# Relative-position bias setup split between the Vector and GpSimd engines, with the ready signals around it and the step order of the third norm

A Trainium2 kernel in raw Bass, reviewed for correctness before it was run.

## The reference

~~~python
import math
import jax
import jax.numpy as jnp
from jax import lax
import numpy as np
D_MODEL = 2048
BATCH = 1
SEQ = 256
DEPTH = 2
CHUNK = 64
Q_BLOCK = 128
N_MEM = 256
MAX_OFFSET = 4096
H_A = 4
DK_A = 64
DV_A = 2 * DK_A
H_B = 6
D_B = 128
FORGET_BIAS_CENTRE = 2.0
H_C = 6
Q_LORA = 512
KV_LORA = 256
D_NOPE = 64
D_ROPE = 32
DV_C = 128
ROPE_THETA = 10000.0
D_MIX = H_A * DV_A + H_B * D_B + H_C * DV_C
SPLIT_SIZES = (H_A * 2 * DK_A, H_A * 2 * DK_A, H_A * DV_A,
               H_B * D_B, H_B * D_B, H_B * D_B, H_B,
               Q_LORA, KV_LORA, D_ROPE)
D_IN = 2 * H_A * 2 * DK_A + H_A * DV_A + 3 * H_B * D_B + H_B + Q_LORA + KV_LORA + D_ROPE
N_BUCKETS = 32
MAX_DISTANCE = 512
H_X = 4
D_X = 128
D_FF = 4096
CONV_W = 3
EPS = 1e-6
NEG_INF = -1e30
kernel_name = "hymba_style_diff_fox_mla_streaming_trunk"
def _split_points():
    pts, acc = [], 0
    for s in SPLIT_SIZES[:-1]:
        acc += s
        pts.append(acc)
    return pts
def rms(x):
    xf = x.astype(jnp.float32)
    return (xf * lax.rsqrt(jnp.mean(xf * xf, axis=-1, keepdims=True) + EPS)).astype(x.dtype)
def rmsnorm(x, g):
    return rms(x) * g.astype(x.dtype)
def rope_angles(positions, dtype):
    inv = ROPE_THETA ** (-jnp.arange(0, D_ROPE, 2, dtype=jnp.float32) / D_ROPE)
    ang = positions.astype(jnp.float32)[..., None] * inv
    return jnp.cos(ang).astype(dtype), jnp.sin(ang).astype(dtype)
def apply_rope(t, cos, sin):
    t1, t2 = t[..., :D_ROPE // 2], t[..., D_ROPE // 2:]
    return jnp.concatenate([t1 * cos - t2 * sin, t2 * cos + t1 * sin], axis=-1)
def t5_bucket(rel):
    half = N_BUCKETS // 2
    max_exact = half // 2
    ret = jnp.where(rel > 0, half, 0)
    n = jnp.abs(rel)
    nf = jnp.maximum(n, 1).astype(jnp.float32)
    large = max_exact + (jnp.log(nf / max_exact) / math.log(MAX_DISTANCE / max_exact)
                         * (half - max_exact)).astype(jnp.int32)
    large = jnp.minimum(large, half - 1)
    return ret + jnp.where(n < max_exact, n, large)
def to_blocks(t):
    b, s = t.shape[0], t.shape[1]
    t = t.reshape((b, s // Q_BLOCK, Q_BLOCK) + t.shape[2:])
    return jnp.moveaxis(t, 1, 0)
def from_blocks(t):
    t = jnp.moveaxis(t, 0, 1)
    return t.reshape((t.shape[0], t.shape[1] * t.shape[2]) + t.shape[3:])
def hybrid_mixer(h, positions, rel_bias, w_in, b_forget, lam, lam_init,
                 q_norm, kv_norm, w_uq, w_ukv, head_norm, w_out):
    B, S, _ = h.shape
    f32 = jnp.float32
    qa, ka, va, qb, kb, vb, fb, cq, ckv, kr = jnp.split(h @ w_in, _split_points(), axis=-1)
    qa = qa.reshape(B, S, H_A, 2, DK_A)
    ka = ka.reshape(B, S, H_A, 2, DK_A)
    va = va.reshape(B, S, H_A, DV_A)
    lam = lam.astype(f32)
    lam_val = jnp.exp(jnp.sum(lam[0] * lam[1])) - jnp.exp(jnp.sum(lam[2] * lam[3])) + lam_init
    qb = qb.reshape(B, S, H_B, D_B)
    kb = kb.reshape(B, S, H_B, D_B)
    vb = vb.reshape(B, S, H_B, D_B)
    log_f = jax.nn.log_sigmoid(fb.astype(f32) + b_forget.astype(f32))
    cum_f = jnp.cumsum(log_f, axis=1)
    cum_f_k = jnp.transpose(cum_f, (0, 2, 1))
    cq = rmsnorm(cq, q_norm)
    ckv = rmsnorm(ckv, kv_norm)
    qc = (cq @ w_uq).reshape(B, S, H_C, D_NOPE + D_ROPE)
    kvc = (ckv @ w_ukv).reshape(B, S, H_C, D_NOPE + DV_C)
    qn, qr = qc[..., :D_NOPE], qc[..., D_NOPE:]
    kn, vc = kvc[..., :D_NOPE], kvc[..., D_NOPE:]
    cos, sin = rope_angles(positions, h.dtype)
    qr = apply_rope(qr, cos[:, :, None], sin[:, :, None])
    kr = apply_rope(kr, cos, sin)
    k_idx = jnp.arange(S)
    def attend_block(args):
        blk, qa_b, qb_b, fq_b, qn_b, qr_b, pq_b = args
        q_idx = blk * Q_BLOCK + jnp.arange(Q_BLOCK)
        chunk_ok = (k_idx[None, :] // CHUNK) <= (q_idx[:, None] // CHUNK)
        frame_ok = k_idx[None, :] <= q_idx[:, None]
        bucket = t5_bucket(positions[:, None, :] - pq_b[:, :, None])
        bias = jnp.moveaxis(rel_bias[bucket], -1, 1)[:, :, None].astype(f32)
        s_a = jnp.einsum('bqhmd,bkhmd->bhmqk', qa_b, ka).astype(f32) * DK_A ** -0.5 + bias
        p_a = jax.nn.softmax(jnp.where(chunk_ok, s_a, NEG_INF), axis=-1)
        p_a = p_a[:, :, 0] - lam_val * p_a[:, :, 1]
        o_a = jnp.einsum('bhqk,bkhd->bqhd', p_a.astype(va.dtype), va)
        s_b = (jnp.einsum('bqhd,bkhd->bhqk', qb_b, kb).astype(f32) * D_B ** -0.5
               + jnp.transpose(fq_b, (0, 2, 1))[..., None] - cum_f_k[:, :, None, :])
        p_b = jax.nn.softmax(jnp.where(frame_ok, s_b, NEG_INF), axis=-1)
        o_b = jnp.einsum('bhqk,bkhd->bqhd', p_b.astype(vb.dtype), vb)
        s_c = (jnp.einsum('bqhd,bkhd->bhqk', qn_b, kn)
               + jnp.einsum('bqhr,bkr->bhqk', qr_b, kr)).astype(f32) * (D_NOPE + D_ROPE) ** -0.5
        p_c = jax.nn.softmax(jnp.where(chunk_ok, s_c, NEG_INF), axis=-1)
        o_c = jnp.einsum('bhqk,bkhd->bqhd', p_c.astype(vc.dtype), vc)
        return o_a, o_b, o_c
    n_blk = S // Q_BLOCK
    o_a, o_b, o_c = lax.map(attend_block, (jnp.arange(n_blk), to_blocks(qa), to_blocks(qb),
                                           to_blocks(cum_f), to_blocks(qn), to_blocks(qr),
                                           to_blocks(positions)))
    o_a = rms(from_blocks(o_a)) * (1.0 - lam_init)
    o_b = rms(from_blocks(o_b))
    o_c = rms(from_blocks(o_c))
    o = jnp.concatenate([o_a.reshape(B, S, -1), o_b.reshape(B, S, -1), o_c.reshape(B, S, -1)],
                        axis=-1) * head_norm.astype(h.dtype)
    return o @ w_out
def memory_xattn(h, mem_n, wq, wkv, wo):
    B, S, _ = h.shape
    q = (h @ wq).reshape(B, S, H_X, D_X)
    k, v = jnp.split(mem_n @ wkv, 2, axis=-1)
    k = k.reshape(B, N_MEM, H_X, D_X)
    v = v.reshape(B, N_MEM, H_X, D_X)
    s = jnp.einsum('bqhd,bkhd->bhqk', q, k).astype(jnp.float32) * D_X ** -0.5
    p = jax.nn.softmax(s, axis=-1)
    o = jnp.einsum('bhqk,bkhd->bqhd', p.astype(v.dtype), v).reshape(B, S, H_X * D_X)
    return o @ wo
def conv_ffn(h, w_up, conv_w, conv_b, w_down):
    S = h.shape[1]
    u = h @ w_up
    up = jnp.pad(u, ((0, 0), (CONV_W - 1, 0), (0, 0)))
    c = conv_b.astype(h.dtype)
    for tap in range(CONV_W):
        c = c + up[:, tap:tap + S] * conv_w[tap]
    gate, val = jnp.split(c, 2, axis=-1)
    return (jax.nn.gelu(gate, approximate=True) * val) @ w_down
def setup_inputs(seed: int = 0) -> dict:
    key = jax.random.key(seed)
    ks = jax.random.split(key, 22)
    f32 = jnp.float32
    def nrm(k, shape, scale):
        return jax.random.normal(k, shape, f32) * scale
    def gain(k, shape):
        return 1.0 + 0.05 * jax.random.normal(k, shape, f32)
    x = nrm(ks[0], (BATCH, SEQ, D_MODEL), 1.0)
    mem = nrm(ks[1], (BATCH, N_MEM, D_MODEL), 1.0)
    offset = jax.random.randint(ks[2], (BATCH, 1), 0, MAX_OFFSET, dtype=jnp.int32)
    positions = offset + jnp.arange(SEQ, dtype=jnp.int32)[None, :]
    rel_bias = nrm(ks[3], (N_BUCKETS, H_A), 0.5)
    w_in = nrm(ks[4], (DEPTH, D_MODEL, D_IN), D_MODEL ** -0.5)
    b_forget = FORGET_BIAS_CENTRE + 0.5 * jax.random.normal(ks[5], (DEPTH, H_B), f32)
    lam = nrm(ks[6], (DEPTH, 4, DK_A), 0.1)
    q_norm = gain(ks[7], (DEPTH, Q_LORA))
    kv_norm = gain(ks[8], (DEPTH, KV_LORA))
    w_uq = nrm(ks[9], (DEPTH, Q_LORA, H_C * (D_NOPE + D_ROPE)), Q_LORA ** -0.5)
    w_ukv = nrm(ks[10], (DEPTH, KV_LORA, H_C * (D_NOPE + DV_C)), KV_LORA ** -0.5)
    head_norm = gain(ks[11], (DEPTH, D_MIX))
    w_out = nrm(ks[12], (DEPTH, D_MIX, D_MODEL), D_MIX ** -0.5)
    norm_gains = gain(ks[13], (DEPTH, 6, D_MODEL))
    mem_norm = gain(ks[14], (DEPTH, D_MODEL))
    wq_x = nrm(ks[15], (DEPTH, D_MODEL, H_X * D_X), D_MODEL ** -0.5)
    wkv_x = nrm(ks[16], (DEPTH, D_MODEL, 2 * H_X * D_X), D_MODEL ** -0.5)
    wo_x = nrm(ks[17], (DEPTH, H_X * D_X, D_MODEL), (H_X * D_X) ** -0.5)
    w_up = nrm(ks[18], (DEPTH, D_MODEL, 2 * D_FF), D_MODEL ** -0.5)
    conv_w = nrm(ks[19], (DEPTH, CONV_W, 2 * D_FF), CONV_W ** -0.5)
    conv_b = nrm(ks[20], (DEPTH, 2 * D_FF), 0.02)
    w_down = nrm(ks[21], (DEPTH, D_FF, D_MODEL), D_FF ** -0.5)
    return {"x": x, "mem": mem, "positions": positions, "rel_bias": rel_bias,
            "w_in": w_in, "b_forget": b_forget, "lam": lam, "q_norm": q_norm,
            "kv_norm": kv_norm, "w_uq": w_uq, "w_ukv": w_ukv, "head_norm": head_norm,
            "w_out": w_out, "norm_gains": norm_gains, "mem_norm": mem_norm,
            "wq_x": wq_x, "wkv_x": wkv_x, "wo_x": wo_x, "w_up": w_up,
            "conv_w": conv_w, "conv_b": conv_b, "w_down": w_down}
def reference(x, mem, positions, rel_bias, w_in, b_forget, lam, q_norm, kv_norm, w_uq, w_ukv,
              head_norm, w_out, norm_gains, mem_norm, wq_x, wkv_x, wo_x, w_up, conv_w, conv_b,
              w_down):
    for i in range(DEPTH):
        g = norm_gains[i]
        lam_init = 0.8 - 0.6 * math.exp(-0.3 * i)
        h = rmsnorm(x, g[0])
        y = hybrid_mixer(h, positions, rel_bias, w_in[i], b_forget[i], lam[i], lam_init,
                         q_norm[i], kv_norm[i], w_uq[i], w_ukv[i], head_norm[i], w_out[i])
        x = x + rmsnorm(y, g[1])
        mem_n = rmsnorm(mem, mem_norm[i])
        h = rmsnorm(x, g[2])
        x = x + rmsnorm(memory_xattn(h, mem_n, wq_x[i], wkv_x[i], wo_x[i]), g[3])
        h = rmsnorm(x, g[4])
        x = x + rmsnorm(conv_ffn(h, w_up[i], conv_w[i], conv_b[i], w_down[i]), g[5])
    return x
_drawn_inputs = setup_inputs
def setup_inputs(seed=0):
    import zlib
    import numpy as np
    out = dict(_drawn_inputs(seed))
    spreads = {}
    factors = {'conv_b': 2.82}
    for name, (base, spread) in spreads.items():
        noise = np.random.default_rng([zlib.crc32(name.encode()), seed]).standard_normal(out[name].shape)
        drawn = base * np.exp(spread * noise) if base else spread * noise
        out[name] = jnp.asarray(drawn.astype(out[name].dtype))
    for name, factor in factors.items():
        out[name] = (out[name] * factor).astype(out[name].dtype)
    return out
~~~

## The kernel before

This version passed the check below.

Parts that the change does not touch are left out, as marked.

~~~python
from contextlib import ExitStack
import numpy as np
import concourse.bass as bass
from concourse import mybir
F32 = mybir.dt.float32
F32R = mybir.dt.float32r
BF16 = mybir.dt.bfloat16
I32 = mybir.dt.int32
ALU = mybir.AluOpType
ACT = mybir.ActivationFunctionType
AX = mybir.AxisListType.X
P = 128
D, SEQ, DEPTH = 2048, 256, 2
TB = SEQ // P
KC = D // P
H_A, DK_A, H_B, D_B, H_C = 4, 64, 6, 128, 6
Q_LORA, KV_LORA, D_NOPE, D_ROPE = 512, 256, 64, 32
D_FF, H_X, D_X, CHUNK = 4096, 4, 128, 64
DQ_C = D_NOPE + D_ROPE
EPS, NEG = 1e-6, -1e30
HEADS = H_A + H_B + H_C
HR = D_ROPE // 2
C_QA, C_KA, C_VA, C_QB, C_KB, C_VB = 0, 512, 1024, 1536, 2304, 3072
C_F, C_CQ, C_CKV = 3840, 3846, 4358
PW = 1024
RAW = 8
SPL = 4
W_IN_GROUPS = [
# ... lines 29 to 36 left out
N_IN = sum(g[2] for g in W_IN_GROUPS)
P_OUT = N_IN
P_MEMK = P_OUT + 32
P_WQ = P_MEMK + 8
P_MEMV = P_WQ + 8
P_WO = P_MEMV + 8
P_UP = P_WO + 8
UPG = 16
P_DOWN = P_UP + 8 * UPG
NPIECES = P_DOWN + 64
assert NPIECES % RAW == 0 and all(p % RAW == 0 for p in (P_OUT, P_MEMK, P_WQ, P_MEMV, P_WO, P_UP, P_DOWN))
G_OUT = len(W_IN_GROUPS)
G_MEMK, G_WQ, G_MEMV, G_WO, G_DOWN, NGROUPS = G_OUT + 4, G_OUT + 6, G_OUT + 8, G_OUT + 9, G_OUT + 13, G_OUT + 17
assert NGROUPS % 2 == 0
HEAD_ORDER = [10, 11, 12, 13, 14, 15, 4, 5, 6, 7, 8, 9, 0, 1, 2, 3]
OUT_HEAD = 6
OUT_ORDER = ([(0, j) for j in range(OUT_HEAD)] + [(1, j) for j in range(OUT_HEAD)]
# ... lines 54 to 56 left out
NCOL = CCONV + 16 * UPG
RBF, RINIT = 0, 2 * H_B
NROW = RINIT + 2
NEAR = [1, 2, 3, 4, 5, 6, 7, 8, 14, 23, 39, 64, 108, 182, 305]
EDGES = [-t + 1 for t in NEAR] + NEAR
RSQRT_BITS = float(0x5f3759df)
SQ_DB = float(np.float32(np.sqrt(D_B)))
HEAD_SEQ = [("C", h) for h in range(H_C)] + [("B", h) for h in range(H_B)] + [("A", h) for h in range(H_A)]
def jobs_of(n):
    return [(n, m) for m in range(2 if HEAD_SEQ[n][0] == "A" else 1)]
JOB = {}
# ... lines 68 to 70 left out
BATCHES = {10: (16, 5, [0, 1, 2]), 4: (10, 11, [3, 4, 5]), 0: (4, 15, [6, 7])}
def layer_steps():
    after = {}
    def at(p, *steps):
        after.setdefault(p, []).extend(steps)
    ends = {}
    p = 0
# ... lines 78 to 135 left out
    at(P_MEMK + 7, ("evac", G_MEMK + 1))
    for i in range(8):
        at(P_MEMK + i // 2, ("upd", 0, i))
        at(P_MEMK + 3 + i // 2, ("h2", i))
    at(P_MEMK + 2, ("load_gain", 1), ("x_stats", 1, 0))
    at(P_MEMK + 4, ("x_stats", 1, 1))
    at(P_MEMK + 6, ("x_rstd", 1))
    at(P_WQ + 1, ("R", "h2"))
    at(P_WQ + 3, ("evac", G_WQ))
    at(P_WQ + 7, ("evac", G_WQ + 1))
    for h in range(H_X):
        at(P_MEMV + (0 if h < 2 else 1), ("XS", h))
        at(P_MEMV + 1 + h, ("XN", h))
        at(P_MEMV + 3 + h, ("XT", h))
    at(P_MEMV + 7, ("evac", G_MEMV), *[("XO", h) for h in range(H_X)])
    for k in range(4):
        at(P_WO + 2 * k + 1, ("evac", G_WO + k))
    at(P_WO + 7, ("y_rstd", 1))
    steps = []
    for p in range(P_UP):
        steps.append(("mm", p))
        steps.extend(sorted(after.get(p, []), key=lambda s: s[0] != "evac"))
        if p < P_UP - 1:
            steps.append(("split", p + SPL))
    steps += [("upd", 1, 0), ("upd", 1, 1), ("h3", 0), ("split", P_UP - 1 + SPL), ("upd", 1, 2)]
    for i in range(8):
        if i + 3 < 8:
            steps.append(("upd", 1, i + 3))
        if i in (2, 5):
            steps.append(("x_stats", 2, i // 5))
        if i == 6:
            steps.append(("x_rstd", 2))
        if i < 7:
            steps.append(("h3", i + 1))
        if i > 0:
            steps.append(("split", P_UP + i - 1 + SPL))
        steps.append(("mm", P_UP + i))
    steps += [("R", "h3"), ("split", P_UP + 7 + SPL)]
    return steps
H1_BEFORE = 4
END_STEPS = [("upd", 2, i) for i in range(8)] + [("h1", i) for i in range(H1_BEFORE)]
STEPS = layer_steps()
def piece_group(p):
    for gi, (_, _, n, _, _) in enumerate(W_IN_GROUPS):
        if p < n:
            return gi, p
        p -= n
def piece_width(p):
    if p >= N_IN:
        return PW
    gi, j = piece_group(p)
    _, kind, _, ch, w = W_IN_GROUPS[gi]
    return P if ch == 0 else ch * w
def bank_items():
    items = []
    for s in STEPS + END_STEPS:
        if s[0] in ("latent_T", "latent_qk_T", "head_T", "O", "T", "forget_scan", "R", "mem_T", "h1", "h2", "h3",
                    "XS", "XT", "XO"):
            items.append(s)
        elif s[0] == "S":
            items += [("S", j) for j in jobs_of(s[1])]
    assert len(items) % 4 == 0, len(items)
    return items
ITEMS = bank_items()
ITEM = {name: w for w, name in enumerate(ITEMS)}
assert len(ITEM) == len(ITEMS)
NITEMS = len(ITEMS)
GROUP = {g[0]: i for i, g in enumerate(W_IN_GROUPS)}
GROUP_END = {}
# ... lines 205 to 216 left out
T_GROUPS = [i for i, g in enumerate(W_IN_GROUPS) if g[1] == "T"] + [G_MEMK, G_MEMK + 1, G_WQ, G_WQ + 1]
T_BEFORE = dict(zip(T_GROUPS, [None] + T_GROUPS))
LATENT_CHUNKS = [[0, 1], [2], [3], [4], [5]]
TSPLITS = [s for s in STEPS + END_STEPS if s[0] in ("latent_T", "head_T", "mem_T", "h1", "h2", "h3", "XO")]
TSPLIT = {name: n for n, name in enumerate(TSPLITS)}
NTSPLIT = len(TSPLITS)
DVE_STEPS = 190
# ... lines 224 to 230 left out
def build(nc, stream, x_in, mem_in, pos_in, posq_in, first_row_in, cols_in, h1_gains_in, rows_in, lam_in, gains_in, out):
    with ExitStack() as ctx:
        def sem(name):
            return ctx.enter_context(nc.semaphore(name))
        base = (nc.sbuf_base + 31) // 32 * 32
        K = 1024
# ... lines 237 to 246 left out
        BIG = 112 * K
# ... lines 248 to 267 left out
        f_row = sb("f_row", [P, SEQ], BIG + 16 * K)
        rel = sb("rel", [P, 384], BIG)
        btmp = sb("btmp", [P, H_A, 384], BIG + 3 * K // 2)
        dtab = sb("dtab", [P, 30, H_A], BIG + 15 * K // 2)
        first_row = sb("first_row", [P, HR + 32 * H_A], BIG + 20 * K)
        inv, tab = first_row[:, 0:HR], first_row[:, HR:].rearrange("p (b h) -> p b h", h=H_A)
        posk_i = sb("posk_i", [P, SEQ], BIG + 21 * K, I32)
        posk = sb("posk", [P, SEQ], BIG + 22 * K)
# ... lines 276 to 287 left out
        SCR = 176 * K
        s_sb = sb("s_sb", [P, 3, 384], SCR)
        p_t = sb("p_t", [P, 384], SCR + 4 * K + 512)
        fa = sb("fa", [P, SEQ], SCR + 6 * K)
# ... lines 292 to 303 left out
        def small(name, shape, dt=F32):
            t = sb(name, shape, off[0], dt)
            off[0] += (int(np.prod(shape[1:])) * 4 + 31) // 32 * 32
            return t
        bias = small("bias", [P, H_A, 384])
        mask_b = small("mask_b", [P, 384])
        mask_c = small("mask_c", [P, 384])
        ident = small("ident", [P, P])
        r_t = small("r_t", [P, SEQ])
# ... lines 313 to 342 left out
        ps = ctx.enter_context(nc.psum_tensor("ps", [P, 8, 512], F32))
# ... lines 344 to 465 left out
        def _(pe):
            pe.sem_inc(split_free, SPL)
            def x_transposes(b, i):
# ... lines 469 to 472 left out
                mm.then_inc(bank_done, 1)
            pe.wait_ge(setup_pool, 1)
            for i in range(H1_BEFORE):
                pe.wait_ge(x_here[i // 2], 16)
                pe.wait_ge(bank_free[i % 4], i // 4 + 1)
                x_transposes(ps[:, 4 + i % 4, :], i)
            with pe.Fori(0, DEPTH) as l:
                def take_bank(item):
                    w = ITEM[item]
                    pe.wait_ge(bank_free[w % 4], l * (NITEMS // 4) + (H1_BEFORE // 4 + w // 4 + 1))
                    return bank(item)
                def take_acc(g, g_count=None):
                    pe.wait_ge(acc_free[g % 2], l * (NGROUPS // 2) + (g // 2 + 1 if g_count is None else g_count))
                def take_piece(p):
                    pe.wait_ge(lo_ready, l * NPIECES + p + 1)
# ... lines 488 to 594 left out
                def x_tile(step):
# ... lines 596 to 599 left out
                    else:
                        pe.wait_ge(*x_block(l, {"h2": 0, "h3": 1, "h1": 2}[kind], i))
                    x_transposes(take_bank(step), i)
                for step in STEPS:
# ... lines 604 to 702 left out
                    elif kind == "T":
                        n = step[1]
                        slot = score_tile_slot(n)
                        if HEAD_SEQ[n][0] == "A":
                            pe.wait_ge(pn_ready, l * H_A + HEAD_SEQ[n][1] + 1)
                        else:
                            pe.wait_ge(p_ready, l * len(JOB) + JOB[(n, 0)] + 1)
# ... lines 710 to 765 left out
        def _(act):
# ... lines 767 to 785 left out
            with act.Fori(0, DEPTH) as l:
# ... lines 787 to 811 left out
                def t_evac_lo(g):
                    group_done(g)
                    if T_BEFORE[g] is not None:
                        act.wait_ge(*acc_read(l, T_BEFORE[g]))
                    act.activation(t_lo[:], ps[:, 2 * (g % 2):2 * (g % 2) + 2, SEQ:2 * SEQ], ACT.Copy).then_inc(t_lo_ready, 1)
# ... lines 817 to 829 left out
                for step in STEPS:
# ... lines 831 to 833 left out
                    elif kind == "evac":
# ... lines 835 to 860 left out
                        for tb in range(TB):
                            a = acc(gi, tb)
                            if name == "cq":
                                moves.append((tb, cq[:, tb, :], a[:, 0:512]))
                            elif name == "ckv":
                                moves.append((tb, ckv[:, tb, :], a[:, 0:288]))
                            elif name == "uqa":
                                moves.append((tb, q_nat[:, tb].rearrange("p h d -> p (h d)")[:, 0:512], a[:, 0:512]))
                            elif name == "small":
                                moves.append((tb, q_nat[:, tb].rearrange("p h d -> p (h d)")[:, 512:576], a[:, 0:64]))
                                moves.append((tb, vc[:, tb, 640:768], a[:, 64:192]))
                            elif name == "ukv0":
                                kv = a[:, 0:384].rearrange("p (h d) -> p h d", d=192)
                                moves.append((tb, k_cat[:, tb, 0:2, 0:64], kv[:, :, 0:64]))
                                moves.append((tb, vc[:, tb, 0:256].rearrange("p (h d) -> p h d", d=P), kv[:, :, 64:192]))
                                moves.append((tb, k_cat[:, tb, 2, 0:64], a[:, 384:448]))
                                moves.append((tb, vc[:, tb, 256:320], a[:, 448:512]))
                            elif name == "ukv1":
                                moves.append((tb, vc[:, tb, 320:384], a[:, 0:64]))
                                kv = a[:, 64:448].rearrange("p (h d) -> p h d", d=192)
                                moves.append((tb, k_cat[:, tb, 3:5, 0:64], kv[:, :, 0:64]))
                                moves.append((tb, vc[:, tb, 384:640].rearrange("p (h d) -> p h d", d=P), kv[:, :, 64:192]))
                                moves.append((tb, k_cat[:, tb, 5, 0:64], a[:, 448:512]))
                            elif name == "va":
                                moves.append((tb, va[:, tb, :], a[:, 0:512]))
                            elif name == "vbf":
                                moves.append((tb, vb[:, tb, 512:768], a[:, 0:256]))
                                moves.append((tb, z_f[:, tb, :], a[:, 256:256 + 2 * H_B]))
                            elif name == "vb":
                                moves.append((tb, vb[:, tb, 0:512], a[:, 0:512]))
                        for tb, dst, src in moves:
                            kw = {"scale": rst_x[:, tb:tb + 1]} if scaled else {}
# ... lines 893 to 904 left out
                    elif step == ("latent", "scale"):
# ... lines 906 to 910 left out
                        ins.then_inc(c_scaled, 1)
                    elif kind in ("latent_T", "head_T", "mem_T", "h1", "h2", "h3", "XO"):
                        tsplit(step)
                    elif kind == "x_stats":
# ... lines 915 to 921 left out
                    elif kind == "osq":
                        n = step[1]
                        hk, h = HEAD_SEQ[n]
                        col = {"A": 0, "B": H_A, "C": H_A + H_B}[hk] + h
                        act.wait_ge(*item_read(l, ("O", n)))
                        if n > 0:
# ... lines 928 to 934 left out
                            act.wait_ge(*item_done(l, ("O", HEADS - 1)))
                        else:
                            act.wait_ge(*acc_read(l, G_OUT + 3))
                        act.dma_start(gain_a[:], gains_in[l * 3 + step[1]].partition_broadcast(P)).then_inc(gain_here, 16)
                    elif kind == "load_mem":
                        act.wait_ge(*item_done(l, ("head_T", 7)))
                        act.dma_start(m_nat[:], mem_in.rearrange("(t p) d -> p t d", p=P)).then_inc(mem_here, 16)
                    elif kind == "mem_stats":
                        tb = step[1]
                        act.wait_ge(mem_here, l * 16 + 16)
                        act.wait_ge(y_sq, l * 24 + 4)
                        if tb == 1:
                            act.wait_ge(mem_sq, l * 2 + 1)
                        act.activation(junk[:], m_nat[:, tb, :], ACT.Square, accum_out=ssq[:, tb:tb + 1]).then_inc(mem_sq, 1)
                    elif kind == "XS":
                        h = step[1]
                        act.wait_ge(xm_ready, l * H_X + h + 1)
                        b = bank(step)
                        for tb in range(TB):
                            ins = act.activation(px[:, h, tb, :], b[:, tb * SEQ:(tb + 1) * SEQ], ACT.Exp,
                                                 bias=nmax[:, h, tb:tb + 1], scale=float(D_X ** -0.5),
                                                 accum_out=sums[:, h, tb:tb + 1])
                        free_bank(ins, step)
                    elif kind == "XT":
                        b = read_bank(step)
                        free_bank(act.activation(px_t[:, step[1]].rearrange("p a b -> p (a b)"), b, ACT.Copy), step)
                    elif kind == "latent_qk_T":
                        h = step[1]
                        b = read_bank(step)
                        if h == 0:
                            act.wait_ge(setup_pool, 3)
                        act.activation(qc_t[0:DQ_C, h, :], b[0:DQ_C, 0:SEQ], ACT.Copy)
                        free_bank(act.activation(kc_t[0:DQ_C, h, :], b[0:DQ_C, SEQ:2 * SEQ], ACT.Copy), step)
                    elif step == ("forget", "exp"):
                        act.wait_ge(f_abs, l + 1)
                        act.activation(e_f[:], e_f[:], ACT.Exp, scale=-1.0).then_inc(f_exp, 1)
                    elif step == ("forget", "ln"):
                        act.wait_ge(f_one, l + 1)
                        act.activation(e_f[:], e_f[:], ACT.Ln).then_inc(f_ln, 1)
                    elif kind == "S":
                        for job in jobs_of(step[1]):
                            j = JOB[job]
                            act.wait_ge(s_ready, l * len(JOB) + j + 1)
                            for tb, (o, nk) in enumerate(((0, P), (P, SEQ))):
                                ins = act.activation(s_sb[:, j % 3, o:o + nk], s_sb[:, j % 3, o:o + nk], ACT.Exp,
                                                     bias=nmax[:, j % 4, tb:tb + 1], accum_out=sums[:, j % 4, tb:tb + 1])
                            ins.then_inc(p_ready, 1)
                    elif kind == "T":
                        n = step[1]
                        b = read_bank(step)
                        if n >= 1:
                            act.wait_ge(*item_done(l, ("O", n - 1)))
                        free_bank(act.activation(p_t[:], b[:, 0:384], ACT.Copy), step)
                def up_split(i, half, j):
                    split_dyn(P_UP + 8 * half + SPL, j, i, 16)
                def up_tail(i, half, j):
                    g = i * 2 + half
                    if j == 0:
                        act.wait_ge(*pieces_used(l, i * 16 + (P_UP + 8 * half + 8)))
                        act.wait_ge(up_free[1 - half], l * (UPG // 2) + i + (1 + half))
                        act.activation(up_lo[:], ps[:, 4 * half:4 * half + 4, SEQ:2 * SEQ], ACT.Copy).then_inc(up_lo_ready, 1)
# ... lines 996 to 1023 left out
                y_squares(G_DOWN + 3, 11)
                for step in END_STEPS:
                    if step[0] == "h1":
                        tsplit(step)
                    if step == ("h1", 0):
                        split(NPIECES - 1 + SPL)
        @block.vector
        def _(dve):
            st = Steps(dve, dve_step)
            def split_lo(slot, rslot, count, width=PW):
                dve.wait_ge(hi_ready, count)
                dve.tensor_tensor(w_lo[:, slot, 0:width], raw[:, rslot, 0:width],
                                  w_hi[:, slot, 0:width].bitcast(F32), ALU.subtract).then_inc(lo_ready, 1)
            dve.sem_inc(up_mul_ready, 1)
            for s in range(2):
                dve.sem_inc(acc_free[s], 1)
                dve.sem_inc(up_free[s], 1)
            for b in range(4):
                dve.sem_inc(bank_free[b], 1)
            dve.memset(o_r[:], 1.0)
            dve.wait_ge(first_here, 64)
            dve.tensor_copy(posk[:], posk_i[:])
            st.done(dve.tensor_copy(posq[:], posq_i[:]))
            st.done(dve.tensor_copy(h1_gains[:], h1_gains_all[:, 0:KC]))
            dve.sem_inc(setup_dve, 1)
            dve.tensor_scalar(rel[:, 0:P], posk[:, 0:P], posq[:, 0:1], None, ALU.subtract)
            dve.tensor_scalar(rel[:, P:384], posk[:], posq[:, 1:2], None, ALU.subtract)
            dve.tensor_tensor(dtab[:, 0:15, :], tab[:, 0:15, :], tab[:, 1:16, :], ALU.subtract)
            dve.tensor_tensor(dtab[:, 15:16, :], tab[:, 17:18, :], tab[:, 0:1, :], ALU.subtract)
            st.done(dve.tensor_tensor(dtab[:, 16:30, :], tab[:, 18:32, :], tab[:, 17:31, :], ALU.subtract))
            dve.sem_inc(tab_ready, 1)
            def lo_tile(dst, chunks, gains, b):
                for kk, c in enumerate(chunks):
                    src, hi = b[:, kk * SEQ:(kk + 1) * SEQ], dst[:, c, 0, :].bitcast(F32)
                    if gains is None:
                        ins = dve.tensor_tensor(dst[:, c, 1, :], src, hi, ALU.subtract)
                    else:
                        ins = dve.scalar_tensor_tensor(dst[:, c, 1, :], src, gains[kk], hi, ALU.mult, ALU.subtract)
                return ins
            for i in range(H1_BEFORE):
                dve.wait_ge(tsplit_hi, i + 1)
                lo_tile(*tsplit_job(("h1", i)), ps[:, 4 + i % 4, :]).then_inc(bank_free[i % 4], 1)
                if i < SPL:
                    split_lo(i, i, i + 1, piece_width(i))
            dve.sem_inc(x_ready, 8)
            for tb in range(TB):
                ins = dve.tensor_scalar(ang[:, tb, :], inv, posq[:, tb:tb + 1], None, ALU.mult)
            st.done(ins)
            inv2pi, magic = float(np.float32(0.5 / np.pi)), 12582912.0
            c1 = 6.28125
            c2 = float(np.float32(np.round((2 * np.pi - c1) * 2 ** 21) / 2 ** 21))
            c3 = float(np.float32(2 * np.pi - c1 - c2))
            for a, quarter in enumerate((0.25, 0.0)):
                t = trig[:, a]
                st.done(dve.tensor_scalar(t, ang[:], inv2pi, quarter, ALU.mult, ALU.add))
                st.done(dve.tensor_scalar(t, t, magic, None, ALU.add))
                st.done(dve.tensor_scalar(t, t, magic, None, ALU.subtract))
                r = kr[:, :, 0:HR]
                st.done(dve.scalar_tensor_tensor(r, t, -c1, ang[:], ALU.mult, ALU.add))
                st.done(dve.scalar_tensor_tensor(r, t, -c2, r, ALU.mult, ALU.add))
                st.done(dve.scalar_tensor_tensor(r, t, -c3, r, ALU.mult, ALU.add))
                st.done(dve.tensor_scalar(r, r, float(quarter * 2 * np.pi), None, ALU.add))
                st.done(dve.tensor_scalar(t, r, 3.1415925, -3.1415925, ALU.min, ALU.max))
            dve.sem_inc(setup_dve, 1)
            SET = st.n
            def rsqrt(out, a, b, parts):
# ... lines 1090 to 1108 left out
            with dve.Fori(0, DEPTH) as l:
# ... lines 1110 to 1123 left out
                def t_evac(g, dst, factors):
                    dve.wait_ge(t_lo_ready, l * len(T_GROUPS) + T_GROUPS.index(g) + 1)
                    st.done(dve.tensor_tensor(dst, ps[:, 2 * (g % 2):2 * (g % 2) + 2, 0:SEQ], t_lo[:], ALU.add))
                    dve.tensor_tensor(dst, dst, factors[:].unsqueeze(1).to_broadcast([P, 2, SEQ]), ALU.mult).then_inc(
                        acc_free[g % 2], 1)
                def y_gain(g, yk, yt, gt):
# ... lines 1130 to 1141 left out
                    dve.wait_ge(y_sq, l * 24 + 2 * yk + 2)
                    dve.sem_inc(acc_free[g % 2], 1)
                def y_rstd():
                    st.done(dve.tensor_reduce(ysum[:], ysq[:], AX, ALU.add))
# ... lines 1146 to 1152 left out
                for step in STEPS:
# ... lines 1154 to 1182 left out
                    elif step == ("latent", "rstd"):
                        dve.wait_ge(lat_sq, l + 1)
                        rsqrt(rst[:, 0:4], 0, 4, [(ssq[:, 0:2], Q_LORA, 2), (ssq[:, 2:4], KV_LORA, 2)])
                        dve.sem_inc(rst_ready, 1)
                    elif step == ("latent", "rope_k"):
                        dve.wait_ge(*acc_read(l, GROUP["ckv"]))
# ... lines 1189 to 1196 left out
                        st.done(dve.tensor_tensor(kr[:, :, HR:], kr[:, :, HR:], rb, ALU.add))
                    elif kind in ("latent_T", "head_T", "mem_T", "h1", "h2", "h3", "XO"):
                        tsplit(step)
                    elif kind == "x_rstd":
                        dve.wait_ge(x_sq, l * 6 + 2 * step[1] + 2)
                        st.done(dve.tensor_reduce(xsum[:], xsq[:], AX, ALU.add))
                        rsqrt(rst_x[:], 8, 8 + TB, [(xsum[:], D, TB)])
                        dve.sem_inc(rstx_ready, 1)
                    elif kind == "mem_rstd":
                        dve.wait_ge(mem_sq, l * 2 + 2)
                        rsqrt(rst_m[:], 8, 8 + TB, [(ssq[:, 0:TB], D, TB)])
                        dve.sem_inc(rstm_ready, 1)
                    elif kind == "y_rstd":
                        y_rstd()
# ... lines 1211 to 1223 left out
                    elif kind == "XS":
                        h = step[1]
                        b = read_bank(step)
                        st.done(dve.tensor_reduce(nmax[:, h, :], b.rearrange("p (t k) -> p t k", t=TB), AX, ALU.max, negate=True))
                        dve.tensor_scalar(nmax[:, h, :], nmax[:, h, :], float(D_X ** -0.5), None, ALU.mult).then_inc(xm_ready, 1)
                    elif kind == "XN":
                        h = step[1]
# ... lines 1231 to 1249 left out
                    elif kind == "k_cat":
                        dve.wait_ge(*acc_read(l, GROUP["ukv1"]))
                        for tb in range(TB):
                            ins = dve.tensor_copy(k_cat[:, tb, :, D_NOPE:], kr[:, tb:tb + 1, :].to_broadcast([P, H_C, D_ROPE]))
                        ins.then_inc(k_cat_ready, 1)
                    elif step == ("forget", "abs"):
                        dve.wait_ge(*acc_read(l, GROUP["vbf"]))
                        bf = rows[:, RBF:RBF + 2 * H_B].unsqueeze(1).to_broadcast([P, TB, 2 * H_B])
                        st.done(dve.tensor_tensor(z_f[:], z_f[:], bf, ALU.add))
                        dve.scalar_tensor_tensor(e_f[:], z_f[:], -1.0, z_f[:], ALU.mult, ALU.max).then_inc(f_abs, 1)
                    elif step == ("forget", "one"):
                        dve.wait_ge(f_exp, l + 1)
                        dve.tensor_scalar(e_f[:], e_f[:], 1.0, None, ALU.add).then_inc(f_one, 1)
                        st.done(dve.tensor_scalar(z_f[:], z_f[:], 0.0, None, ALU.min))
                    elif step == ("forget", "log_f"):
                        dve.wait_ge(f_ln, l + 1)
                        dve.tensor_tensor(z_f[:], z_f[:], e_f[:], ALU.subtract).then_inc(lf_ready, 1)
                    elif kind == "forget_scan":
# ... lines 1268 to 1272 left out
                        dve.wait_ge(*item_read(l, step))
                        st.done(dve.tensor_scalar(f_row[0:n2, :], f_row[0:n2, :], SQ_DB, None, ALU.mult))
                        st.done(dve.tensor_reduce(lamv[0:n2, 6:7], ident[0:n2, 0:H_B], AX, ALU.add))
                        st.done(dve.tensor_scalar(lamv[0:n2, 7:8], lamv[0:n2, 6:7], -1.0, 1.0, ALU.mult, ALU.add))
                        dve.tensor_scalar(fa[0:n2, :], f_row[0:n2, :], lamv[0:n2, 6:7], lamv[0:n2, 7:8], ALU.mult, ALU.add)
                        st.done(dve.tensor_scalar(f_row[0:n2, :], f_row[0:n2, :], -1.0, None, ALU.mult))
                        for h in range(H_B):
                            ins = dve.tensor_scalar(fb[0:n2, h, :], f_row[0:n2, :], ident[0:n2, H_B + h:H_B + h + 1],
                                                    ident[0:n2, h:h + 1], ALU.mult, ALU.add)
                        ins.then_inc(fab_ready, 1)
                    elif kind == "S":
# ... lines 1284 to 1288 left out
                        else:
                            dve.wait_ge(setup_pool, 2)
                        tile = bias[:, h, :] if hk == "A" else (mask_b if hk == "B" else mask_c)[:]
                        for job in jobs_of(n):
                            j = JOB[job]
                            b = read_bank(("S", job))
                            if j >= 3:
                                prev = next(m for (m, mm_) in JOB if JOB[(m, mm_)] == j - 3)
                                dve.wait_ge(*item_done(l, ("T", prev)))
                            s = s_sb[:, j % 3, :]
                            ins = dve.scalar_tensor_tensor(s, b[:, 0:384], float(scale), tile, ALU.mult, ALU.add)
                            free_bank(ins, ("S", job))
                            dve.wait_ge(*item_read(l, ("S", job)))
                            dve.tensor_reduce(nmax[:, j % 4, 0:1], s[:, 0:P], AX, ALU.max, negate=True)
                            dve.tensor_reduce(nmax[:, j % 4, 1:2], s[:, P:384], AX, ALU.max, negate=True).then_inc(s_ready, 1)
                    elif kind == "N":
# ... lines 1305 to 1308 left out
                        if hk == "A":
                            j0 = jl - 1
                            s0, s1 = s_sb[:, j0 % 3, :], s_sb[:, jl % 3, :]
                            dve.reciprocal(rcp[:, 0, :], sums[:, j0 % 4, :])
                            st.done(dve.reciprocal(rcp[:, 1, :], sums[:, jl % 4, :]))
                            st.done(dve.tensor_scalar(rcp[:, 1, :], rcp[:, 1, :], lamv[:, 4:5], None, ALU.mult))
                            for tb, (o, nk) in enumerate(((0, P), (P, SEQ))):
                                ins = dve.tensor_scalar(s1[:, o:o + nk], s1[:, o:o + nk], rcp[:, 1, tb:tb + 1], None, ALU.mult)
                            st.done(ins)
                            for tb, (o, nk) in enumerate(((0, P), (P, SEQ))):
# ... lines 1319 to 1321 left out
                        else:
                            col = (H_A if hk == "B" else H_A + H_B) + h
                            st.done(dve.reciprocal(o_r[:, :, col], sums[:, jl % 4, :]))
                    elif kind == "O":
                        n = step[1]
                        hk, h = HEAD_SEQ[n]
                        col = {"A": 0, "B": H_A, "C": H_A + H_B}[hk] + h
                        b = read_bank(step)
                        ins = dve.tensor_copy(o_nat[:, :, col * P:(col + 1) * P], b[:, 0:2 * P].rearrange("p (t d) -> p t d", t=TB))
                        free_bank(ins, step)
                    elif kind == "onorm":
# ... lines 1333 to 1342 left out
                        if h0 == 0:
                            st.done(dve.tensor_scalar(v, v, rows[:, RINIT + 1:RINIT + 2], None, ALU.mult))
                        for tb in range(TB):
                            o = o_nat[:, tb, h0 * P:h1 * P].rearrange("p (h d) -> p h d", d=P)
                            ins = dve.tensor_tensor(o, o, v[:, tb].unsqueeze(2).to_broadcast([P, nh, P]), ALU.mult)
                        ins.then_inc(on_ready, 1)
                dve.wait_ge(*item_read(l, ("R", "h3")))
                dve.sem_inc(gate, 1)
                def up_split(i, half, j):
                    split_dyn(P_UP + 8 * half + SPL, j, i, 16)
                def up_tail(i, half, j):
                    g = i * 2 + half
                    if j == 0:
                        dve.wait_ge(up_lo_ready, l * UPG + g + 1)
                        dve.tensor_tensor(up_u[:], ps[:, 4 * half:4 * half + 4, 0:SEQ], up_lo[:], ALU.add).then_inc(up_sum, 1)
                        dve.wait_ge(up_sum, l * UPG + g + 1)
                        dve.tensor_tensor(up_u[:], up_u[:], r_t[:].unsqueeze(1).to_broadcast([P, 4, SEQ]), ALU.mult).then_inc(
                            up_free[half], 1)
                    if j == 2:
# ... lines 1362 to 1399 left out
                y_rstd()
                for step in END_STEPS:
                    if step[0] == "upd":
                        x_update(y_f, step[2])
                    else:
                        tsplit(step)
                    if step == ("h1", 0):
                        split(NPIECES - 1 + SPL)
                assert st.n == DVE_STEPS, ("DVE_STEPS", st.n)
        @block.gpsimd
        def _(pool):
            pool.memset(ident[:], 0.0)
            pool.memset(mask_b[:], 0.0)
            pool.memset(mask_c[:], 0.0).then_inc(pool_step, 1)
            pool.wait_ge(pool_step, 1)
            pool.affine_select(out=ident[:], in_=ident[:], compare_op=ALU.not_equal, fill=1.0, base=0,
                               pattern=[[-1, P]], channel_multiplier=1).then_inc(setup_pool, 1)
            pool.affine_select(out=mask_b[:, 0:P], in_=mask_b[:, 0:P], compare_op=ALU.is_ge, fill=NEG, base=0,
                               pattern=[[-1, P]], channel_multiplier=1).then_inc(pool_step, 1)
            pool.affine_select(out=mask_b[:, P:384], in_=mask_b[:, P:384], compare_op=ALU.is_ge, fill=NEG, base=P,
                               pattern=[[-1, SEQ]], channel_multiplier=1).then_inc(pool_step, 1)
            pool.memset(mask_c[0:CHUNK, CHUNK:P], NEG).then_inc(pool_step, 1)
            pool.memset(mask_c[0:CHUNK, 384 - CHUNK:384], NEG).then_inc(pool_step, 1)
            pool.wait_ge(pool_step, 5)
            pool.sem_inc(setup_pool, 1)
            pool.wait_ge(tab_ready, 1)
            def over_heads(row):
                return row.unsqueeze(1).to_broadcast([P, H_A, 384])
            def over_columns(col):
                return col.unsqueeze(2).to_broadcast([P, H_A, 384])
            pool.tensor_tensor(bias[:], over_heads(mask_c[:]), over_columns(tab[:, 15, :]), ALU.add).then_inc(pool_step, 1)
            n = 6
            pool.wait_ge(pool_step, n)
            pool.sem_inc(setup_pool, 1)
            for j in range(30):
                pool.tensor_scalar(ind[:], rel[:], float(EDGES[j]), None, ALU.is_ge).then_inc(pool_step, 1)
                n += 1
                pool.wait_ge(pool_step, n)
                pool.tensor_tensor(btmp[:], over_heads(ind[:]), over_columns(dtab[:, j, :]), ALU.mult).then_inc(pool_step, 1)
                n += 1
                pool.wait_ge(pool_step, n)
                pool.tensor_tensor(bias[:], bias[:], btmp[:], ALU.add).then_inc(pool_step, 1)
                n += 1
            pool.wait_ge(pool_step, n)
            pool.sem_inc(bias_done, 1)
            with pool.Fori(0, DEPTH) as l:
                pool.wait_ge(par_here, l * 48 + 48)
                pool.sem_inc(gate, 1)
                with pool.Fori(0, UPG // 2) as i:
                    for half in range(2):
                        g = i * 2 + half
                        pool.wait_ge(up_mul_ready, l * UPG + g + 1)
                        pool.tensor_copy(cw[:], cols[:, bass.ds(g * 16 + CCONV, 16)]).then_inc(cw_ready, 1)
                        pool.wait_ge(cw_ready, l * UPG + g + 1)
                        pool.wait_ge(up_free[half], l * (UPG // 2) + i + 2)
                        pool.sem_inc(gate, 1)
                        for nt in range(4):
                            ins = pool.tensor_scalar(up_c[:, nt, :], up_u[:, nt, :], cw[:, 4 * nt + 2:4 * nt + 3],
                                                     cw[:, 4 * nt + 3:4 * nt + 4], ALU.mult, ALU.add)
                        ins.then_inc(up_aff_ready, 1)
def _stream(w):
    def piece(rows_cols, chunks):
        n = rows_cols.shape[1]
        a = rows_cols.reshape(chunks, P, n).transpose(1, 0, 2).reshape(P, chunks * n)
        if a.shape[1] < PW:
# ... lines 1465 to 1510 left out
def kernel(**inputs):
# ... lines 1512 to 1518 left out
    for l in range(DEPTH):
# ... lines 1520 to 1529 left out
        cols[l, :, CKVN:CKVN + 2] = column(w["kv_norm"][l])
        conv = np.concatenate([w["conv_w"][l], w["conv_b"][l][None]], axis=0)
        conv = conv.reshape(4, 2, UPG, 2, P).transpose(4, 2, 1, 3, 0)
        cols[l, :, CCONV:] = conv.reshape(P, UPG * 16)
# ... lines 1534 to 1545 left out
    args = [nc.dram_tensor(n, a.shape, mybir.dt.from_np(a.dtype), kind="ExternalInput").ap() for n, a in arrays.items()]
    out = nc.dram_tensor("out", (SEQ, D), F32, kind="ExternalOutput").ap()
# ... lines 1548 to 1551 left out
~~~

## The change

The change moves the start of the bias table build, meaning the mask plus far-bucket term and the first of the 30 bucket edges, from GpSimd to the Vector engine. GpSimd then adds only edges 1 to 29, so the table is ready sooner. The Scalar engine's first write over the area that held the bucket table now waits on `tab_ready`, because the Vector engine has become the last reader of that table. In the step list the last `h3` tile is placed ahead of `("x_rstd", 2)`, so that its split does not queue behind the row statistics.

~~~diff
--- before.py
+++ after.py
@@ -162,12 +162,12 @@
         if i + 3 < 8:
             steps.append(("upd", 1, i + 3))
         if i in (2, 5):
             steps.append(("x_stats", 2, i // 5))
+        if i < 7:
+            steps.append(("h3", i + 1))
         if i == 6:
             steps.append(("x_rstd", 2))
-        if i < 7:
-            steps.append(("h3", i + 1))
         if i > 0:
             steps.append(("split", P_UP + i - 1 + SPL))
         steps.append(("mm", P_UP + i))
     steps += [("R", "h3"), ("split", P_UP + 7 + SPL)]
@@ -961,9 +961,9 @@
                     elif kind == "latent_qk_T":
                         h = step[1]
                         b = read_bank(step)
                         if h == 0:
-                            act.wait_ge(setup_pool, 3)
+                            act.wait_ge(tab_ready, 1)
                         act.activation(qc_t[0:DQ_C, h, :], b[0:DQ_C, 0:SEQ], ACT.Copy)
                         free_bank(act.activation(kc_t[0:DQ_C, h, :], b[0:DQ_C, SEQ:2 * SEQ], ACT.Copy), step)
                     elif step == ("forget", "exp"):
                         act.wait_ge(f_abs, l + 1)
@@ -1050,8 +1050,16 @@
             dve.tensor_scalar(rel[:, P:384], posk[:], posq[:, 1:2], None, ALU.subtract)
             dve.tensor_tensor(dtab[:, 0:15, :], tab[:, 0:15, :], tab[:, 1:16, :], ALU.subtract)
             dve.tensor_tensor(dtab[:, 15:16, :], tab[:, 17:18, :], tab[:, 0:1, :], ALU.subtract)
             st.done(dve.tensor_tensor(dtab[:, 16:30, :], tab[:, 18:32, :], tab[:, 17:31, :], ALU.subtract))
+            dve.wait_ge(setup_pool, 2)
+            st.done(dve.tensor_tensor(bias[:], mask_c[:].unsqueeze(1).to_broadcast([P, H_A, 384]),
+                                      tab[:, 15, :].unsqueeze(2).to_broadcast([P, H_A, 384]), ALU.add))
+            st.done(dve.tensor_scalar(s_sb[:, 0, :], rel[:], float(EDGES[0]), None, ALU.is_ge))
+            for h in range(H_A):
+                ins = dve.scalar_tensor_tensor(bias[:, h, :], s_sb[:, 0, :], dtab[:, 0, h:h + 1], bias[:, h, :],
+                                               ALU.mult, ALU.add)
+            st.done(ins)
             dve.sem_inc(tab_ready, 1)
             def lo_tile(dst, chunks, gains, b):
                 for kk, c in enumerate(chunks):
                     src, hi = b[:, kk * SEQ:(kk + 1) * SEQ], dst[:, c, 0, :].bitcast(F32)
@@ -1426,13 +1434,10 @@
             def over_heads(row):
                 return row.unsqueeze(1).to_broadcast([P, H_A, 384])
             def over_columns(col):
                 return col.unsqueeze(2).to_broadcast([P, H_A, 384])
-            pool.tensor_tensor(bias[:], over_heads(mask_c[:]), over_columns(tab[:, 15, :]), ALU.add).then_inc(pool_step, 1)
-            n = 6
-            pool.wait_ge(pool_step, n)
-            pool.sem_inc(setup_pool, 1)
-            for j in range(30):
+            n = 5
+            for j in range(1, 30):
                 pool.tensor_scalar(ind[:], rel[:], float(EDGES[j]), None, ALU.is_ge).then_inc(pool_step, 1)
                 n += 1
                 pool.wait_ge(pool_step, n)
                 pool.tensor_tensor(btmp[:], over_heads(ind[:]), over_columns(dtab[:, j, :]), ALU.mult).then_inc(pool_step, 1)
~~~

## The check

The check is the build for the chip, then a run in the instruction-level simulator with its race detector on. The run must end, and the outputs must be finite and agree with the reference within bounds. The ways it can end:

A. it passes
B. a data race: two accesses to the same memory (SBUF, PSUM or DRAM) that nothing orders, a PSUM bank conflict among them
C. a semaphore race: a wait that different increments can meet, or an increment or clear that is not ordered with a wait and can change what the wait sees
D. deadlock or hang: instructions wait on each other for ever, whether the build finds the cycle, the simulator stops, or the run times out
E. NaN or inf turns up in an output or on the way
F. wrong values: finite, but they differ from the reference by more than the check allows
G. a read of memory that was never written or still holds another tile's data, or an access out of bounds
H. the build refuses the kernel: no space, an operand or instruction that the hardware rules do not allow, or a check of the builder such as low-precision accumulation
I. the chip stops the program with an error

## The review, before the run

**`bias`: two writers.** The Vector engine now writes `bias[:]` and updates it in place for each head. GpSimd then reads and writes it in `pool.tensor_tensor(bias[:], bias[:], btmp[:], ALU.add)`. The handover is `st.done(ins)`, then `dve.sem_inc(tab_ready, 1)`, against `pool.wait_ge(tab_ready, 1)`, which still precedes the edge loop. Only the last of the four head updates carries the increment. That is the idiom of the neighbouring code, where `rel` and two of the `dtab` writes are also covered by one later `st.done`. `bias_done` still comes after the last GpSimd add.

**Read after write on the Vector engine.** The broadcast add, the `s_sb[:, 0, :]` indicator and `dtab` each end in `st.done` before they are used. The four head updates touch disjoint `bias[:, h, :]` rows.

**`mask_c` and `setup_pool`.** The new `dve.wait_ge(setup_pool, 2)` needs both the identity select's increment and the `sem_inc` after `pool.wait_ge(pool_step, 5)`. The count of 5 is one memset, two `mask_b` selects and two `mask_c` memsets. GpSimd waits on nothing from the Vector engine before that point, so there is no cycle with `tab_ready`.

The maximum of `setup_pool` falls from 3 to 2. The visible waits are 1 (PE), 2 (Vector, twice) and the old 3, which was replaced. A wait for 3 in an omitted line would hang, but none is shown.

**`pool_step` count.** It stands at 5, and `n = 5` matches. For j = 1 the indicator reaches 6 and is waited for, the product reaches 7 and is waited for, and the add reaches 8. The next indicator's wait for 9 covers that add. There are 29 trips of 3, so the final wait is for 92, and exactly 92 increments exist.

**`qc_t` over the old table.** The old wait for `setup_pool` 3 covered GpSimd's read of `tab[:, 15, :]`. That read is now on the Vector engine ahead of `tab_ready`, so `act.wait_ge(tab_ready, 1)` covers it. `inv` shares `first_row` and is read after `tab_ready` for `ang`. It was not covered by the old wait either; the latent path orders it, through later Vector work such as `rope_k` and `k_cat`. The GpSimd loop's `rel`, `dtab`, `ind` and `btmp` outlived the old wait as well, so that exposure is unchanged. `tab_ready` is never lowered in the code shown, so the second layer's wait passes.

**`s_sb` as setup scratch.** This deserves the least trust, since several tiles placed at `SCR` are in omitted lines. Later S jobs write the slot from the same engine. `ind` should not share it: C-head S jobs write `s_sb` after waiting only for `setup_pool` 2, not `bias_done`, and the earlier version passed. A Scalar scratch tile there would be written inside the loop. By then bank, piece and `x_ready` signals come from Vector code after this block. Only a setup-time DMA into that range could collide, and none is visible.

**Step counter.** Three more `st.done` calls move setup from 20 to 23. `SET = st.n` is taken afterwards. `DVE_STEPS` is a constant fixed before the build and checked at the loop's end, so it reads as a per-trip count that setup does not enter.

**`h3` and `x_rstd` order.** Only i = 6 changes. `x_rstd` is not in `ITEMS` or `TSPLITS`, so banks and split numbers do not move. It needs `x_stats` from i = 5, which the Scalar engine issues before its own `h3` 7. `("R", "h3")` still follows both. No visible wait makes `h3` 7 need `rst_x`.

**Values and operand rules.** `EDGES[0]` is 0 and pairs with `dtab[:, 0]` = tab 0 − tab 1, as before. The addition order is the same, and product then add in fp32 matches the two former instructions. Broadcast operands of both shapes and in-place `scalar_tensor_tensor` already occur on this engine. All SBUF operands start at partition 0, and no PSUM is involved.

Chances: A 90, B 4, C 1, D 2, E 0.5, F 1, G 0.5, H 1, I 0.
Forecast: A

## The result

The version passed the check.

## Which parts matter

Each of these was run through the same check:

- the change without its part at lines 965 to 965 (from `act.wait_ge(setup_pool, 3)`) of the kernel before: deadlocked ("DeadlockException: Deadlock detected! / simulate(): machine quiescent with 16 timeline(s) still parked — deadlock: /   core 0 I-10894: parked on SemWait { wait: SyncWait { sync_type: semaphore, id: 161, ant_name: Some("up_free0"), wait_mode: sem_ge_reg, wait_value: None, wait_reg: Some("Pool_tmp_10891") }, receive_overhead_ns: 8 }")
- the change without its part at lines 1054 to 1054 (from `dve.sem_inc(tab_ready, 1)`) of the kernel before: read memory that it had not written, or went out of bounds ("RuntimeError: Attempt to read data for sbuf tensor bias_108 (id: 65) accessed memory that's uninitialized")
- the change without its part at lines 1430 to 1434 (from `pool.tensor_tensor(bias[:], over_heads(mask_c[:]), over_columns(tab[:,`) of the kernel before: failed with a data race ("RaceCondition: Single-core race (core 0) / WRITE(qc_t_59) without proper synchronization with prior op READ(first_row_79) which is Pool instruction #14, but this WRITE is only synchronized with Pool instructions through #13. / Prior Instruction I-10705 :  PL TensorTensor wait:S[tab_ready]>=1 out=[dt.float32@bias_108_set:[[1536, 128], [1, 1536]]] in=[dt.float32@mask_c_110_set:[[384, 128], [0, 4], [1, 384]], dt.float32@first_row_79_set+76:[[144, 128], [1, 4], [0, 384]]] op=AluOpType.add  update:S[pool_step]++1")

## Why

**What the change had to move together.** The mask plus far-bucket term and the first edge left GpSimd for the Vector engine. Three things depended on where that work sat: who writes `bias` first, who last reads `tab`, and how far `setup_pool` and `pool_step` count. The three runs with a part left out each break one of these.

**First write of `bias`.** Vector now writes `bias[:]` and adds edge 0 for each head. GpSimd's first access is the read in `pool.tensor_tensor(bias[:], bias[:], btmp[:], ALU.add)` at j = 1. Between them stand `st.done(ins)`, `dve.sem_inc(tab_ready, 1)` and GpSimd's wait on `tab_ready`. Without the Vector block the run stopped on uninitialized `bias_108`. Putting the `sem_inc` ahead of the block would leave the two engines' accesses to `bias` unordered (not run).

**`qc_t` over the old table.** The kept GpSimd add gave a race: WRITE(qc_t_59) against READ(first_row_79). So `qc_t` does lie on the bucket table. In that run Scalar's guard was the wait for `tab_ready`, while GpSimd read `tab[:, 15, :]` after its own wait for `tab_ready`. That semaphore therefore could not cover the read. In the full change the read is on Vector and is closed by its own `st.done` before the `sem_inc`, so `act.wait_ge(tab_ready, 1)` covers it.

**The highest value of `setup_pool`.** Increments now come from the identity select and from the `sem_inc` after `pool.wait_ge(pool_step, 5)`, two in all. With `act.wait_ge(setup_pool, 3)` left in place, the run deadlocked.

The tool names GpSimd on `up_free0`, which is downstream. In code order Scalar stops first, inside `STEPS` at `latent_qk_T` for h = 0. Its `up_tail`, which increments `up_lo_ready`, comes after `STEPS`. Vector's `up_tail` waits for `up_lo_ready` before it increments `up_free[half]`. GpSimd's first wait there asks for 0 + 0 + 2 = 2, and setup supplied only 1. GpSimd thus waits for Vector, Vector for Scalar, and Scalar for a count nobody raises.

**`mask_c`.** Vector reads it after `dve.wait_ge(setup_pool, 2)`. GpSimd reaches that count after its own waits on `pool_step` only, and its wait on `tab_ready` comes later, so there is no cycle. Omitting the Vector wait would leave the read unordered against GpSimd's memsets (not run).

**`pool_step`.** It is 5 before the loop: one memset, two `mask_b` selects and two `mask_c` memsets. With `n = 5` and 29 trips of three, the last wait asks for 92, and 92 increments exist. Keeping `n = 6` would make the first wait ask for 7 when only 6 had been raised (not run). Keeping `range(30)` without the moved add would count edge 0 twice (not run).

**Scratch and step count.** `s_sb[:, 0, :]` holds the indicator during setup. The race detector reported nothing on it. The three new `st.done` calls did not trip `assert st.n == DVE_STEPS`.

**Not settled.** No run isolates the swap of `h3` 7 and `x_rstd` or the choice of `s_sb`. The pass shows only that they hold together with the rest. Whether the table is ready sooner was not measured.

## On a chip

The VectorE page of the Trainium skill says that on trn2 a Vector instruction can, in the default ordering mode, read stale data from the Vector instruction just before it when neither a semaphore nor another Vector instruction separates them. The new chain `bias`, `s_sb[:, 0, :]`, head updates therefore rests on `st.done` making the engine wait, which the simulator's race detector accepted. Nothing shown comes from a chip run.

## The review in hindsight

The forecast of A was right. The deciding step was the search for the last reader of the table: "That read is now on the Vector engine ahead of `tab_ready`, so `act.wait_ge(tab_ready, 1)` covers it." The run that kept GpSimd's add confirms both the overlap of `qc_t` with `first_row` and that `tab_ready` covers the read only once the read has left GpSimd.

The count of `setup_pool`, "falls from 3 to 2", named the deadlock that appeared when the old Scalar wait was kept. The `pool_step` arithmetic to 92 stands as well.

The suspicion over `s_sb` as setup scratch did not come true. It was argued from engine order and from the lack of a visible DMA, and the clean race check is what closed it.

## What to carry to other kernels

When work moves from one engine to another, list every semaphore whose count included it, and recompute both the highest value reached and each wait against it. One kept wait for 3 on a count that now stops at 2 deadlocked here, and the tool named an engine far downstream. Also find which later tile reuses the moved work's inputs: its guard must cover the last reader on the new engine. A semaphore count that this reader itself waits for before the read does not cover the read.
